# Rework of the down-projection operand preparation: weight-pair sums moved into an accumulating DMA, and the high/low splits of the activation blocks moved from the final phase into the up-projection loop

A Trainium2 kernel in Tile, reviewed for correctness before it was run.

## The reference

~~~python
import jax, jax.numpy as jnp
from jax import lax
import numpy as np
D_MODEL = 1024
BATCH = 1
SEQ = 512
DEPTH = 1
HEAD_DIM = 64
N_FOX_HEADS = 8
N_SB_HEADS = 8
FOX_WIDTH = N_FOX_HEADS * HEAD_DIM
SB_WIDTH = N_SB_HEADS * HEAD_DIM
IN_COLS = 3 * FOX_WIDTH + N_FOX_HEADS + 3 * SB_WIDTH + 2 * D_MODEL
D_FF = 2816
CONV_WIDTH = 3
Q_BLOCK = 128
LN_EPS = 1e-5
N_MOD = 6
DEEPNORM_ALPHA = (2.0 * DEPTH) ** 0.25
DEEPNORM_BETA = (8.0 * DEPTH) ** -0.25
ATTN_SCALE = HEAD_DIM ** -0.5
kernel_name = "fox_stickbreak_gated_hybrid_deepnorm_adaln"
def _split_points():
    cols = [FOX_WIDTH] * 3 + [N_FOX_HEADS] + [SB_WIDTH] * 3 + [D_MODEL] * 2
    return [int(v) for v in np.cumsum(cols)[:-1]]
def _layer_norm(x, g, b):
    xf = x.astype(jnp.float32)
    mu = jnp.mean(xf, axis=-1, keepdims=True)
    var = jnp.mean(jnp.square(xf - mu), axis=-1, keepdims=True)
    y = (xf - mu) * lax.rsqrt(var + LN_EPS)
    return (y * g.astype(jnp.float32) + b.astype(jnp.float32)).astype(x.dtype)
def _to_heads(t, n_heads):
    b, s, _ = t.shape
    return t.reshape(b, s, n_heads, HEAD_DIM).transpose(0, 2, 1, 3)
def _merge_heads(t):
    b, h, s, d = t.shape
    return t.transpose(0, 2, 1, 3).reshape(b, s, h * d)
def _blocks(t):
    b, h, s = t.shape[:3]
    nb = s // Q_BLOCK
    t = t.reshape((b, h, nb, Q_BLOCK) + t.shape[3:])
    return jnp.moveaxis(t, 2, 0)
def _unblocks(t):
    nb, b, h, qb, d = t.shape
    return jnp.moveaxis(t, 0, 2).reshape(b, h, nb * qb, d)
def _forgetting_attention(q, k, v, log_f):
    s_len = q.shape[2]
    cum = jnp.cumsum(log_f, axis=-1)
    kpos = jnp.arange(s_len)
    def block(args):
        qi, cqi, bi = args
        qpos = bi * Q_BLOCK + jnp.arange(Q_BLOCK)
        logits = (jnp.einsum('bhqd,bhkd->bhqk', qi, k).astype(jnp.float32) * ATTN_SCALE
                  + cqi[..., None] - cum[:, :, None, :])
        causal = kpos[None, :] <= qpos[:, None]
        logits = jnp.where(causal, logits, -jnp.inf)
        p = jax.nn.softmax(logits, axis=-1)
        return jnp.einsum('bhqk,bhkd->bhqd', p.astype(v.dtype), v)
    nb = s_len // Q_BLOCK
    out = lax.map(block, (_blocks(q), _blocks(cum), jnp.arange(nb, dtype=jnp.int32)))
    return _unblocks(out)
def _stick_breaking_attention(q, k, v):
    s_len = q.shape[2]
    kpos = jnp.arange(s_len)
    def block(args):
        qi, bi = args
        qpos = bi * Q_BLOCK + jnp.arange(Q_BLOCK)
        z = jnp.einsum('bhqd,bhkd->bhqk', qi, k).astype(jnp.float32) * ATTN_SCALE
        strict = kpos[None, :] < qpos[:, None]
        log_beta = jax.nn.log_sigmoid(z)
        log_one_minus = jnp.where(strict, jax.nn.log_sigmoid(-z), 0.0)
        rest = lax.cumsum(log_one_minus, axis=3, reverse=True) - log_one_minus
        a = jnp.where(strict, jnp.exp(log_beta + rest), 0.0)
        return jnp.einsum('bhqk,bhkd->bhqd', a.astype(v.dtype), v)
    nb = s_len // Q_BLOCK
    out = lax.map(block, (_blocks(q), jnp.arange(nb, dtype=jnp.int32)))
    return _unblocks(out)
def _causal_depthwise_conv(h, w, b):
    s_len = h.shape[1]
    hp = jnp.pad(h, ((0, 0), (CONV_WIDTH - 1, 0), (0, 0)))
    out = b
    for tap in range(CONV_WIDTH):
        out = out + hp[:, tap:tap + s_len, :] * w[tap]
    return out
def setup_inputs(seed: int = 0) -> dict:
    key = jax.random.key(seed)
    ks = jax.random.split(key, 17)
    f32 = jnp.float32
    d = D_MODEL
    nrm = lambda k, shape, s: jax.random.normal(k, shape, f32) * s
    return {
        "x": nrm(ks[0], (BATCH, SEQ, d), 1.0),
        "c": nrm(ks[1], (BATCH, d), 1.0),
        "w_ada": nrm(ks[2], (d, N_MOD * d), 0.1 * d ** -0.5),
        "b_ada": nrm(ks[3], (N_MOD * d,), 0.01),
        "w_in": nrm(ks[4], (d, IN_COLS), d ** -0.5),
        "b_forget": jnp.linspace(1.0, 5.0, N_FOX_HEADS, dtype=f32) + nrm(ks[5], (N_FOX_HEADS,), 0.1),
        "w_fox_proj": nrm(ks[6], (FOX_WIDTH, d), FOX_WIDTH ** -0.5),
        "w_sb_proj": nrm(ks[7], (SB_WIDTH, d), SB_WIDTH ** -0.5),
        "w_o": nrm(ks[8], (d, d), DEEPNORM_BETA * d ** -0.5),
        "ln1_g": 1.0 + nrm(ks[9], (d,), 0.02),
        "ln1_b": nrm(ks[10], (d,), 0.02),
        "w_up": nrm(ks[11], (d, 2 * D_FF), d ** -0.5),
        "conv_w": nrm(ks[12], (CONV_WIDTH, 2 * D_FF), CONV_WIDTH ** -0.5),
        "conv_b": nrm(ks[13], (2 * D_FF,), 0.01),
        "w_down": nrm(ks[14], (D_FF, d), DEEPNORM_BETA * D_FF ** -0.5),
        "ln2_g": 1.0 + nrm(ks[15], (d,), 0.02),
        "ln2_b": nrm(ks[16], (d,), 0.02),
    }
def reference(x, c, w_ada, b_ada, w_in, b_forget, w_fox_proj, w_sb_proj, w_o,
              ln1_g, ln1_b, w_up, conv_w, conv_b, w_down, ln2_g, ln2_b):
    for _ in range(DEPTH):
        mod = c @ w_ada + b_ada
        sh1, sc1, gt1, sh2, sc2, gt2 = [m[:, None, :] for m in jnp.split(mod, N_MOD, axis=-1)]
        u = x * (1.0 + sc1) + sh1
        proj = u @ w_in
        q_a, k_a, v_a, f_a, q_b, k_b, v_b, g_a, g_b = jnp.split(proj, _split_points(), axis=-1)
        log_f = jax.nn.log_sigmoid((f_a + b_forget).astype(jnp.float32)).transpose(0, 2, 1)
        y_fox = _merge_heads(_forgetting_attention(
            _to_heads(q_a, N_FOX_HEADS), _to_heads(k_a, N_FOX_HEADS), _to_heads(v_a, N_FOX_HEADS), log_f))
        y_sb = _merge_heads(_stick_breaking_attention(
            _to_heads(q_b, N_SB_HEADS), _to_heads(k_b, N_SB_HEADS), _to_heads(v_b, N_SB_HEADS)))
        merged = jax.nn.sigmoid(g_a) * (y_fox @ w_fox_proj) + jax.nn.sigmoid(g_b) * (y_sb @ w_sb_proj)
        attn_out = merged @ w_o
        x = _layer_norm(DEEPNORM_ALPHA * x + (1.0 + gt1) * attn_out, ln1_g, ln1_b)
        u2 = x * (1.0 + sc2) + sh2
        h = _causal_depthwise_conv(u2 @ w_up, conv_w, conv_b)
        h_gate, h_val = jnp.split(h, 2, axis=-1)
        ffn_out = (jax.nn.silu(h_gate) * h_val) @ w_down
        x = _layer_norm(DEEPNORM_ALPHA * x + (1.0 + gt2) * ffn_out, ln2_g, ln2_b)
    return x
_drawn_inputs = setup_inputs
def setup_inputs(seed=0):
    import zlib
    import numpy as np
    out = dict(_drawn_inputs(seed))
    spreads = {}
    factors = {'b_ada': 6.635,
     'ln1_g': 2.728,
     'ln1_b': 2.798,
     'conv_b': 8.0,
     'ln2_g': 2.859,
     'ln2_b': 2.858}
    for name, (base, spread) in spreads.items():
        noise = np.random.default_rng([zlib.crc32(name.encode()), seed]).standard_normal(out[name].shape)
        drawn = base * np.exp(spread * noise) if base else spread * noise
        out[name] = __import__('jax').numpy.asarray(drawn.astype(out[name].dtype))
    for name, factor in factors.items():
        out[name] = (out[name] * factor).astype(out[name].dtype)
    return out
~~~

## The kernel before

This version passed the check below.

Parts that the change does not touch are left out, as marked.

~~~python
from contextlib import ExitStack
import concourse.bass as bass
import concourse.tile as tile
from concourse import mybir
from concourse.masks import make_identity
from concourse._compat import with_exitstack
F32 = mybir.dt.float32
F32R = mybir.dt.float32r
BF16 = mybir.dt.bfloat16
AF = mybir.ActivationFunctionType
ALU = mybir.AluOpType
AX = mybir.AxisListType
PSUM = bass.MemoryType.PSUM
P = 128
T = 512
D = 1024
KT = D // P
NB = T // P
DFF = 2816
FT = DFF // P
FP = FT // 2
H = T // 2
NH = 8
ALPHA = 2.0 ** 0.25
EPS = 1e-5
NEG = -1.0e30
W1C = 904
NG = 5
PAIRS = [(1, p) for p in range(4)] + [(0, p) for p in range(4)]
TILES = [(c, p) for p in range(1, 8) for c in "qk"]
TILES += [("sb", j) for j in range(NG, KT)] + [("fox", j) for j in range(KT)]
NZ = 58
LOADS = 5
WBUFS = 3
AHEAD = 2
NSPLIT = 3
LATE = 6
EARLY = 2
WARM = 14
CUT = 5
FILL = (15, 18, 18), (11, 11, 11)
@with_exitstack
def layer_kernel(ctx: ExitStack, tc: tile.TileContext, out, xT, x, cT, crow, wa0, wa1, bcol, bgt, w1, wct, wv, bf,
                 wp, wo, lncol, lnrow, wup, cwb, wdp):
    nc = tc.nc
    ctx.enter_context(tc.manual_schedule(engines={nc.sync.engine}))
    V, S, G, PE = nc.vector, nc.scalar, nc.gpsimd, nc.tensor
    cons = ctx.enter_context(tc.tile_pool(name="cons", bufs=1))
    t13 = [tc.dram_tile([P, 1024], F32, name=f"t13_{p}") for p in range(FP)]
    wgt = [tc.dram_tile([P, 512], F32, name=f"wgt_{q}") for q in range(LATE)]
    stg = ctx.enter_context(tc.tile_pool(name="stg", bufs=1))
    pp = ctx.enter_context(tc.tile_pool(name="pp", bufs=8, space=PSUM))
    zp = ctx.enter_context(tc.tile_pool(name="zp", bufs=1))
    st0 = ExitStack()
    early = st0.enter_context(tc.tile_pool(name="early", bufs=1))
# ... lines 56 to 59 left out
    def bank():
        return pp.tile([P, 512], F32, name=nm("ps"), tag="ps")
    def paced(start, after):
        d = mybir.DependencyInfo(mybir.DependencyClass.Sync, mybir.DependencyReason.DATA)
        tc.add_manual_dep(start.ins, after.ins.name, d, reason="paced")
    def const(shape, dt, s):
        return cons.tile(shape, dt, name=s, tag=s)
    def fl(ap):
        return ap.bitcast(F32)
    def hi_of(o, i, scale=1.0):
        S.activation(o, i, AF.Copy, scale=scale)
    def lo_of(o, i, hi):
        return V.tensor_tensor(o, i, fl(hi), ALU.subtract)
    cbc = const([P, D], F32, "cbc")
    cbr = early.tile([1, 512], F32, name="cbr", tag="cbr")
# ... lines 75 to 79 left out
    warm = early.tile([P, 512], BF16, name="warm", tag="warm")
# ... lines 81 to 98 left out
    G.tensor_copy(dg[:, 384:512], ident)
    bfs = const([NH, 1], F32, "bfs")
    modc = const([P, 4, KT], F32, "modc")
    modr = const([P, 4, KT, 2], F32, "modr")
    def z(dt, s, shape=(P, 512)):
        return zp.tile(list(shape), dt, name=nm(s), tag="z", bufs=NZ)
    def mm3(ps, wh, wl, ah, al, first, last):
        PE.matmul(ps, wh, ah, start=first, stop=False)
        PE.matmul(ps, wh, al, start=False, stop=False)
        return PE.matmul(ps, wl, ah, start=False, stop=last)
    items = []
    state = {"load": 0, "proc": 0}
    def add_item(src, proc, cols=1024):
        items.append([src, proc, cols, None, None])
        return len(items) - 1
    def weights(i, ahead=AHEAD):
        while state["load"] < min(len(items), i + LOADS):
            it = items[state["load"]]
            it[3] = stg.tile([P, 1024], F32, name=nm("raw"), tag="raw", bufs=LOADS)
            c = 0
            for src in it[0] if isinstance(it[0], list) else [it[0]]:
                w = src.shape[-1]
                nc.sync.dma_start(it[3][:, c : c + w], src)
                c += w
            state["load"] += 1
            while state["proc"] <= state["load"] - LOADS:
                process()
        while state["proc"] < min(len(items), i + 1 + ahead):
            process()
        return items[i][4]
    def process():
        it = items[state["proc"]]
        if state["proc"] < EARLY:
            with tc.issue_after(state["k" if state["proc"] else "after"].ins):
                it[4] = it[1](it[3])
        else:
            it[4] = it[1](it[3])
        state["proc"] += 1
    def split_proc(r, cols=1024):
        h = stg.tile([P, 1024], F32R, name=nm("wh"), tag="wh", bufs=WBUFS)
        l = stg.tile([P, 1024], F32R, name=nm("wl"), tag="wl", bufs=WBUFS)
        state["hi"] = S.activation(h[:, 0:cols], r[:, 0:cols], AF.Copy)
        lo_of(l[:, 0:cols], r[:, 0:cols], h[:, 0:cols])
        return h, l
    uh, ul, w1s, mods = [], [], [], []
    grp = [bank() for _ in range(8)]
    pend = {}
    fpad = early.tile([P, KT, P], F32R, name="fpad", tag="fpad")
    G.memset(fl(fpad), 0.0)
# ... lines 148 to 154 left out
    def mod_col(w, col, wt):
        mod_sum(w, col, wt, slice(0, D), 0)
        b, o = bcols[:, w, col : col + 1], modc[:, w, col : col + 1]
        return V.tensor_tensor(o, modr[:, w, col, 0:1], b, ALU.add)
    def first_load(j):
        wa = [early.tile([P, D], F32, name=nm("wa"), tag="wa", bufs=5) for _ in range(2)]
        r = stg.tile([P, 1024], F32, name=nm("raw"), tag="raw", bufs=LOADS)
        xt = z(F32, "xt")
        if j == 0:
# ... lines 164 to 169 left out
            nc.sync.dma_start(r[:, 384:W1C], w1[j][:, 384:W1C])
        else:
            nc.sync.dma_start(wa[0], wa0[j, 0])
            nc.sync.dma_start(r[:, 0:W1C], w1[j])
# ... lines 174 to 179 left out
    def first_acc(j):
        wa = pend[j][0]
        if j == 0:
# ... lines 183 to 188 left out
            for q in range(2):
                raw = modr[:, q, j, :]
                state["modc"] = V.scalar_tensor_tensor(modc[:, q, j : j + 1], raw[:, 0:1], raw[:, 1:2], bcols[:, q, j : j + 1], ALU.add, ALU.add)
        else:
            mod_col(0, j, wa[0])
            state["modc"] = mod_col(1, j, wa[1])
    def first_split(j):
        r = pend[j][2]
        h = stg.tile([P, 1024], F32R, name=nm("wh"), tag="wh", bufs=WBUFS)
        l = stg.tile([P, 1024], F32R, name=nm("wl"), tag="wl", bufs=WBUFS)
        hi_of(h[:, 0:W1C if j else 384], r[:, 0:W1C if j else 384])
        pend[j][2:] = [h, l, r]
    def first_pad(j):
        h, l, r = pend[j][2:]
        if j == 0:
            hi_of(h[:, 384:W1C], r[:, 384:W1C])
            c = slice(384, W1C)
            lo_of(l[:, c], r[:, c], h[:, c])
        f = slice(W1C - NH, W1C)
        hi_of(fpad[:, j, 0:NH], r[:, f])
        lo_of(fpad[:, j, 64 : 64 + NH], r[:, f], h[:, f])
    def first_mod(j):
        wa, xt = pend[j][0:2]
# ... lines 212 to 214 left out
        if j:
            h, l, r = pend[j][2:]
            with tc.issue_after(state["modc"].ins):
                state["after"] = lo_of(l[:, 0:W1C], r[:, 0:W1C], h[:, 0:W1C])
            with tc.issue_after(u.ins):
                u = state["u"] = S.activation(xt, xt, AF.Identity, bias=sh, scale=sc)
            with tc.issue_after(state["after"].ins):
                state["after"] = lo_of(b, xt, a)
        else:
            h, l, r = pend[j][2:]
            ts = V.tensor_scalar(xt, xt, sc, sh, ALU.mult, ALU.add)
            with tc.issue_after(ts.ins):
                ts = lo_of(l[:, 0:384], r[:, 0:384], h[:, 0:384])
            with tc.issue_after(ts.ins):
                state["after"] = lo_of(b, xt, a)
        with tc.issue_after(u.ins), tc.issue_after(state["after"].ins):
            first_pad(j)
# ... lines 232 to 240 left out
    def first_mm(j, gs):
        ops = [(g, n, m) for g in gs for n, m in enumerate(first_ops(j, g))]
        if j < KT - 1:
            ops.sort(key=lambda o: o[1] + 3 * (o[0] == 7))
        for g, n, (w, u) in ops:
            PE.matmul(grp[g], w, u, start=j == 0 and n == 0, stop=j == KT - 1 and n == (1 if g == 7 else 2))
    for j in range(2):
        first_load(j)
# ... lines 249 to 251 left out
    for j in range(KT):
# ... lines 253 to 263 left out
        if j < KT - 1:
            first_mm(j, range(5, 8))
        else:
            first_mm(j, (2, 0, 1, 7, 3, 4, 5, 6))
    st0.close()
    st2 = ExitStack()
    att = st2.enter_context(tc.tile_pool(name="att", bufs=1, reuse_waits="tile"))
    OFS = ((0, 0), (2, 0), (0, 128), (1, 0))
    SEG = (((0, 128), (128, 512)), ((0, 512),), ((0, 256),))
    ptc = [[att.tile([P, 512], F32R, name=f"ptc{i}{e}", tag=f"ptc{i}{e}") for e in range(2)] for i in range(2)]
# ... lines 274 to 276 left out
    s2t = [att.tile([68, 512], F32R, name=f"s2_{i}", tag=f"s2_{i}") for i in range(4)]
    m2t = [att.tile([68, 512], F32R, name=f"m2_{i}", tag=f"m2_{i}") for i in range(4)]
# ... lines 279 to 283 left out
    chi = att.tile([NH, 2, 512], F32R, name="chi", tag="chi")
    fq = [z(F32, "fq", (NH, 512)) for i in range(2)]
    def forget_evac():
        S.activation(fq[0], grp[7][64 : 64 + NH, :], AF.Copy)
        V.scalar_tensor_tensor(fq[1], grp[7][0:NH, :], bfs, fq[0], ALU.add, ALU.add)
    def forget(after):
        with tc.issue_after(after.ins):
# ... lines 291 to 293 left out
        V.scalar_tensor_tensor(fq[1], fq[1], 0.0, fq[0], ALU.min, ALU.subtract)
        V.tensor_tensor_scan(fq[0], ones[0:NH, 0:1].broadcast_to([NH, 512]), fq[1], 0.0, ALU.mult, ALU.add)
        hi_of(chi[:, 0, :], fq[0])
        lo_of(chi[:, 1, :], fq[0], chi[:, 0, :])
        gated.append(True)
        for h in range(4):
# ... lines 300 to 314 left out
    def idx(br, h):
        return h if br == 1 else NH + h
    def q_evac(br, p, ps):
        for hh in range(2):
            h = 2 * p + hh
            r = slice(64 * hh, 64 * hh + 64)
            s1 = z(F32R, "s1")
            hi_of(s1[0:64, :], ps[r, :], 0.125)
            d = hd.setdefault((br, h), {})
            d["s1"] = s1
            if br == 0:
                s2 = s2t[slot_free(idx(br, h))]
                hi_of(s2[0:64, :], ps[r, :], 0.125)
                d["s2"] = s2
            else:
                d["s2"] = s1
        for hh in range(2):
# ... lines 332 to 334 left out
    def k_evac(br, p, ps):
        for hh in range(2):
            h = 2 * p + hh
            r = slice(64 * hh, 64 * hh + 64)
            m1 = z(F32R, "m1")
            hi_of(m1[0:64, :], ps[r, :])
            hi_of(m1[64:128, :], ps[r, :])
            d = hd.setdefault((br, h), {})
            d["m1"], d["m2"] = m1, m2t[slot_free(idx(br, h))]
        for hh in range(2):
            r = slice(64 * hh, 64 * hh + 64)
            d = hd[(br, 2 * p + hh)]
            state["k"] = lo_of(d["m2"][0:64, :], ps[r, :], d["m1"][0:64, :])
    def v_evac(br, j, half, ps):
        vv = z(F32R, "vv")
        v3 = vv.rearrange("s (p q d) -> s p q d", q=4, d=64)
        p3 = ps[:, half * 256 : (half + 1) * 256].rearrange("s (p q d) -> s p q d", q=2, d=64)
        hi_of(v3[:, :, 0::3, :], p3)
        lo_of(v3[:, :, 1:3, :], p3, v3[:, :, 0::3, :])
        vt[(br, j, half)] = vv
    def v_part(br, h, j):
# ... lines 356 to 358 left out
    def v_proc(r):
        h, l = split_proc(r)
        items[vfi[0]].append(state["hi"])
        return h, l
    def vgroup(br, q, n):
# ... lines 364 to 370 left out
        for k, j in kj:
# ... lines 372 to 376 left out
            if k == KT - 1:
                for half in range(2):
                    v_evac(br, j, half, ps[j])
            yield 3
    def proj(n, after):
        ps = bank()
        h, l = weights(n)
        for k in range(KT):
            c = slice(k * P, (k + 1) * P)
            mm3(ps, h[:, c], l[:, c], uh[k], ul[k], k == 0, k == KT - 1)
            yield 3
        after(ps)
    def stage_a(br, h):
# ... lines 390 to 410 left out
        if br == 0:
            sm = att.tile([P, 12], F32, name=nm("sm"), tag="sm", bufs=3)
# ... lines 413 to 418 left out
            for i in (0, 2, 1, 3):
                b, o = OFS[i]
                c = slice(o, o + (i + 1) * P)
                V.tensor_scalar_mul(pt[b][:, c], pt[b][:, c], sm[:, 8 + i : 9 + i])
        else:
            for b in (0, 2, 1):
                w = SEG[b][-1][1]
# ... lines 426 to 433 left out
        d["pt"] = pt
        scored.add(idx(br, h))
        if br == 0 and h + 4 < NH:
            decay_rows(h + 4)
        if br == 1 and h >= 4 and gated:
            decay_rows(h - 4)
    TRL = (((0, 0), (0, 1), (0, 2), (0, 3)), ((1, 1), (1, 2), (1, 3)), ((3, 3), (2, 2), (2, 3)))
    def stage_b(br, h):
# ... lines 442 to 445 left out
        for e, lst in enumerate(TRL):
            bk = bank()
            w = len(lst) * P
            for q, (j, i) in enumerate(lst):
                b, o = OFS[i]
# ... lines 451 to 459 left out
    AVL = ((0, 0, 0, 0, 512), (1, 1, 0, 128, 384), (2, 2, 256, 256, 256), (3, 2, 0, 256, 256))
    yf, yh, yl = {}, {}, {}
    def stage_c(br, h):
# ... lines 463 to 470 left out
        tmp = z(F32, "ytmp")
        a, b = (slice(0, 64), slice(64, 128)) if h % 2 == 0 else (slice(64, 128), slice(0, 64))
        S.activation(tmp[a, :], ps[b, :], AF.Copy)
        V.tensor_tensor(yf[p][a, :], ps[a, :], tmp[a, :], ALU.add)
        if h % 2 == 1:
            yh[p], yl[p] = z(F32R, "yh"), z(F32R, "yl")
            hi_of(yh[p], yf[p])
            lo_of(yl[p], yf[p], yh[p])
    def gt_tile(i):
        t = cons.tile([P, D], F32, name=f"gt{i}", tag="gt")
# ... lines 481 to 484 left out
    def ada_proc(n):
        def f(r):
# ... lines 487 to 494 left out
            for e in range(2):
                k = 2 * q + e
                if k > 0:
                    V.scalar_tensor_tensor(acc, r[:, e * 512 : (e + 1) * 512], cTs[:, k : k + 1], acc, ALU.mult, ALU.add)
        return f
    def ada_split(g, n):
        weights(n, 0)
        acc = ada_st[g]
        ah, al = z(F32R, "ach"), z(F32R, "acl")
        hi_of(ah, acc)
        lo_of(al, acc, ah)
        ada_st[g] = ah, al
        yield 0
    def ada_sum(g):
        ah, al = ada_st.pop(g)
        ps = bank()
        i = 0 if g < 2 else 1
        if gt[i] is None:
            gt[i] = gt_tile(i)
        PE.matmul(ps, onesr, ah, start=True, stop=False)
        PE.matmul(ps, onesr, al, start=False, stop=True)
        t = gt[i][:, (g % 2) * 512 : (g % 2 + 1) * 512]
        V.scalar_tensor_tensor(t, ps, 1.0, t, ALU.add, ALU.add)
        yield 4
    sg, ma, wps = {}, {}, {}
    def gate_after(br, j):
# ... lines 521 to 524 left out
    def bproj(br, j, n, after):
        ps = bank()
        h, l = weights(n)
        for q in range(4):
            c = slice(((j % 2) * 4 + q) * P, ((j % 2) * 4 + q + 1) * P)
            mm3(ps, h[:, c], l[:, c], yh[(br, q)], yl[(br, q)], q == 0, q == 3)
            yield 3
        m = sg.pop((br, j))
        V.tensor_tensor(m, ps, m, ALU.mult)
        after(m)
    woh, wol = [], []
    def wo_proc(r):
# ... lines 537 to 539 left out
        for e in range(2):
            c = slice(e * 512, (e + 1) * 512)
            hi_of(h[e], r[:, c])
            lo_of(l[e], r[:, c], h[e])
        woh.append(h)
        wol.append(l)
# ... lines 546 to 550 left out
    def wdc_proc(r):
        h = [z(F32R, "wdh") for _ in range(2)]
        l = [z(F32R, "wdl") for _ in range(2)]
        for e in range(2):
            c = slice(e * 512, (e + 1) * 512)
            state["last"] = S.activation(h[e], r[:, c], AF.Copy)
            lo_of(l[e], r[:, c], h[e])
        return h, l
    def split_cols(cols):
# ... lines 560 to 565 left out
    def add_ada(n=1):
        for _ in range(n):
            if skip[0]:
                skip[0] -= 1
            elif adas[0] < 24:
                add_item(wa1[adas[0]], ada_proc(adas[0]))
                adas[0] += 1
                if adas[0] in (4, 8):
                    stream.append((ada_split, (adas[0] // 4 - 1, len(items) - 1)))
                    sums.append([len(stream) + 3, adas[0] // 4 - 1])
    marks = {}
    seq = PAIRS
    def add_proj(n, after):
        stream.append((proj, (add_item(wct[TILES.index(n)], split_proc), after)))
        flush_sum(len(stream))
    def flush_sum(n):
        if sums and n >= sums[0][0]:
# ... lines 583 to 588 left out
    def add_pair(p):
        br, pr = seq[p]
        for c, ev in (("q", q_evac), ("k", k_evac)):
            if (c, p) in TILES:
                add_proj((c, p), lambda ps, ev=ev: ev(br, pr, ps))
                marks[(p, c)] = len(stream)
                add_ada(p > 1)
    def add_values(br, ada):
        for j in range(4):
            late = br == 0 and j == 2
            n = add_item(wv[br, j], v_proc if late else split_proc)
            if late:
                vfi.append(n)
            stream.append((vgroup, (br, j, n)))
            add_ada(ada)
    def add_gate(br, j):
        add_proj(("sb" if br == 1 else "fox", j), gate_after(br, j))
        add_ada()
    gb = list(range(NG, KT))
    add_pair(1)
    add_values(1, 1)
    marks["v1"] = len(stream)
    add_pair(2)
    add_gate(1, gb.pop(0))
    add_pair(3)
    add_gate(1, gb.pop(0))
    add_pair(4)
    marks["vf"] = len(stream) + 2
    add_values(0, 0)
    add_gate(1, gb.pop(0))
    add_pair(5)
    marks["y1"] = len(stream)
    bj = list(range(KT))
    for p, nb in (6, 3), (7, 5):
# ... lines 623 to 627 left out
    def merge(j):
        def f(m):
            G.tensor_tensor(m, m, ma[j], ALU.add)
            a, b = z(F32R, "mh"), z(F32R, "ml")
            hi_of(a, m)
            lo_of(b, m, a)
            mh.append(a)
            ml.append(b)
# ... lines 636 to 641 left out
    for j in range(3):
        add_gate(0, j)
    marks["y0"] = len(stream)
    flush_sum(1 << 30)
    for j in range(KT):
# ... lines 647 to 653 left out
    while wos[0] < KT:
        add_wo()
    last_wo = len(items) - 1
    cur = {"n": 0, "g": None}
    lim = [0]
# ... lines 659 to 689 left out
    for n, (b, h) in enumerate(heads):
        f1, f2, f3 = FILL[n // 8]
        if n + 2 < 16:
            if n == 6:
                fill_to(marks["vf"])
                forget(items[vfi[0]][5])
            if n % 2 == 0:
                fill_to(marks[(n // 2 + 1, "k")])
# ... lines 698 to 709 left out
        if n == 15:
            lim[0] = len(stream)
        fill(f3)
    fill(1 << 30)
    st2.close()
    st3 = ExitStack()
    u2p = st3.enter_context(tc.tile_pool(name="u2p", bufs=1, reuse_waits="tile"))
    u2h = u2p.tile([P, KT, 512], F32R, name="u2h", tag="u2h")
    u2l = u2p.tile([P, KT, 512], F32R, name="u2l", tag="u2l")
# ... lines 719 to 723 left out
    V.tensor_tensor(bm, lnc[:, 1, :], modc[:, 3, :], ALU.mult)
    V.tensor_tensor(bm, bm, modc[:, 2, :], ALU.add)
    epsc = const([P, 1], F32, "epsc")
    G.memset(epsc, EPS)
    def ln_stats(st):
        mv = cons.tile([P, 8], F32, name=nm("mv"), tag="mv", bufs=2)
# ... lines 730 to 734 left out
        V.scalar_tensor_tensor(t, y, y, v, ALU.mult, ALU.mult)
        V.scalar_tensor_tensor(y, t, -3.0, y, ALU.add, ALU.mult)
        return mv[:, 0:1], y
    def ln_row(n):
# ... lines 739 to 741 left out
        if n % 2 == 0:
            for e in range(2):
                S.activation(t[e], t[e], AF.Copy, scale=-0.5 * ALPHA)
        else:
            for e in range(2):
                S.activation(t[e], t[e], AF.Copy, scale=ALPHA)
# ... lines 748 to 766 left out
    def o_norm(i):
        xn, ps2 = o_st.pop(i)
        st = cons.tile([P, 2, 6], F32, name=nm("st"), tag="st", bufs=2)
        for e in range(2):
            ps = ps2[e]
            V.scalar_tensor_tensor(xn[e], xn[e], ALPHA, ps, ALU.mult, ALU.add)
            V.bn_stats(st[:, e, :], xn[e])
        mu, rs = ln_stats(st)
# ... lines 775 to 777 left out
    def o_turn(i):
        tb = slice(i * P, (i + 1) * P)
        xn = x1[i]
        pts = [bank(), bank()]
        ufs = [z(F32, "uf2"), z(F32, "uf2")]
        for e in range(2):
            for q in range(4):
                PE.transpose(pts[e][:, q * P : (q + 1) * P], xn[e][:, q * P : (q + 1) * P], ident)
        for q in range(4):
            c = slice(q * P, (q + 1) * P)
            S.activation(ufs[0][:, c], pts[0][:, c], AF.Identity, bias=bm[:, q : q + 1], scale=gm[:, q : q + 1])
            V.tensor_scalar(ufs[1][:, c], pts[1][:, c], gm[:, q + 4 : q + 5], bm[:, q + 4 : q + 5], ALU.mult, ALU.add)
        for e in range(2):
            uf = ufs[e].rearrange("p (a b) -> p a b", b=P)
            hi_of(u2h[:, 4 * e : 4 * e + 4, tb], uf)
            lo_of(u2l[:, 4 * e : 4 * e + 4, tb], uf, u2h[:, 4 * e : 4 * e + 4, tb])
    def o_x1(i, e):
        if not lnr:
            lnr.extend([ln_row(0), ln_row(1)])
        V.tensor_tensor(x1[i][e], x1[i][e], lnr[0][e], ALU.mult)
        V.tensor_tensor(x1[i][e], x1[i][e], lnr[1][e], ALU.add)
    def pair_proc(k):
        def f(r):
            b, d = items[k][4], [r[:, 0:512], r[:, 512:1024]]
            s = [b[:, 0:512], b[:, 512:1024]]
            V.tensor_tensor(s[0], s[0], s[1], ALU.add)
            V.tensor_tensor(s[1], s[1], d[0], ALU.add)
            V.tensor_tensor(d[0], d[0], s[0], ALU.add)
            V.tensor_tensor(d[1], d[1], d[0], ALU.add)
            w = wdc_proc(r)
            with tc.issue_after(state["last"].ins):
                S.dma_start(t13[pi.index((k, k + 1))], b)
            return w
        return f
    wui, wai, pi = [], {}, []
    def add_pair_items(p):
        k = add_item(wdp[p][:, 0:1024], lambda r: r)
        pi.append((k, add_item(wdp[p][:, 1024:2048], pair_proc(k))))
    for n in range(2 * FT):
        wui.append(add_item(wup[n], split_proc))
        if n % 4 == 3 and adas[0] < 32:
            add_item(wa1[adas[0]], ada_proc(adas[0]))
            wai[adas[0]] = len(items) - 1
            adas[0] += 1
        if n >= 5 and n % 4 == 1 and n < 2 * FT - 1:
            add_pair_items((n - 5) // 4)
        if 0 <= n - 2 * FT + LATE + 2 < LATE:
            q = n - 2 * FT + LATE + 2
            add_item(wdp[FP - LATE + q][:, 1024:1536], scale_proc(q), 512)
    ai, dci, cli, ci = [], [], [], []
    def add_late():
        if len(cli) < LATE:
            q = len(cli)
            cli.append(add_item([wgt[q], wdp[FP - LATE + q][:, 1536:2048]], wdc_proc))
    for p in range(FP):
        ai.append(add_item([wdp[p][:, 0:512], t13[p][:, 0:512]], split_proc))
        if p == 1:
            add_pair_items(FP - 1)
        if p in (3, 7):
            add_late()
    for p in range(0, FP, 2):
        ws = [t13[q][:, 512:1024] for q in range(p, min(p + 2, FP))]
        dci.append(add_item(ws, split_cols(512 * len(ws)), 512 * len(ws)))
        if p >= 2:
            add_late()
    for p in range(FP - LATE):
        ci.append(add_item(wdp[p][:, 1024:2048], split_proc))
    def up_mm(ps, h, l, ts):
        for k in range(KT):
            c = slice(k * P, (k + 1) * P)
            m = mm3(ps[:, ts], h[:, c], l[:, c], u2h[:, k, ts], u2l[:, k, ts], k == 0, k == KT - 1)
        return m
    weights(last_wo, 0)
    for ks in (range(CUT), range(CUT, KT)):
        for i in range(2):
            o_mm(i, ks)
            if ks[-1] == KT - 1:
                o_norm(i)
    for i in range(2, NB):
        o_mm(i, range(KT))
        o_norm(i)
        for t in ((0, 1), (2,))[i - 2]:
            o_turn(t)
    weights(wui[0], 0)
    bks = [bank() for n in range(NSPLIT)]
    for n in range(NSPLIT):
        wt = weights(wui[n], 1 if n + 1 < NSPLIT else 0)
        up_mm(bks[n], wt[0], wt[1], slice(0, 256))
        if n == NSPLIT - 2:
            o_turn(3)
    hs, ops, s4s = [], [], []
    lo, hi = slice(0, H), slice(H, T)
    top = [slice(i * P, (i + 1) * P) for i in range(2)]
    bot = [slice(H + i * P, H + (i + 1) * P) for i in range(2)]
    def blocks(e, o):
        g = z(F32, "sg1")
        if len(ops) % 2 == 0:
            s4s.append(z(F32, "sg4"))
        s4 = s4s[-1][:, lo if len(ops) % 2 == 0 else hi]
        ops.append([e, o, g, s4])
        V.tensor_tensor(g[:, lo], e[:, hi], e[:, lo], ALU.subtract)
        V.tensor_tensor(g[:, hi], o[:, lo], e[:, lo], ALU.subtract)
        V.tensor_tensor(e[:, lo], g[:, hi], e[:, hi], ALU.add)
        V.tensor_tensor(s4, o[:, hi], e[:, lo], ALU.subtract)
        yield
        fh, fo = z(F32R, "fh"), z(F32R, "fo")
        for d, t in ((lo, e), (hi, o)):
            hi_of(fh[:, d], t[:, lo])
            lo_of(fo[:, d], t[:, lo], fh[:, d])
        ops[-1] += [fh, fo]
        yield
    def product(ps, ah, al, bh, bl, first, last):
        PE.matmul(ps, ah, bh, start=first, stop=False)
        PE.matmul(ps, ah, bl, start=False, stop=False)
        return PE.matmul(ps, al, bh, start=False, stop=last)
    yz = []
    def early_products(p):
        if p == 0:
            yz.extend([[bank() for _ in range(2)] for _ in range(2)])
        h, l = weights(pi[p][1])
        fh, fo = ops[p].pop(4), ops[p].pop(4)
        for a, rows in enumerate((top, bot)):
            for i in range(2):
                product(yz[a][i], fh[:, rows[i]], fo[:, rows[i]], h[a], l[a], p == 0, p == FP - 1)
    hc = []
    for n in range(2 * FT):
        if n < NSPLIT:
            h, l = items[wui[n]][4]
            ps = bks[n]
            up_mm(ps, h, l, slice(256, 512))
        else:
            ps = bank()
            h, l = weights(wui[n], min(LOADS - 1, wui[min(n + 2, 2 * FT - 1)] - wui[n]))
            up_mm(ps, h, l, slice(0, 512))
            if n % 2 == 0 and 6 <= n < 22:
# ... lines 913 to 915 left out
            if n in (20, 33):
                g = 6 if n == 20 else 7
                list(ada_split(g, wai[4 * g + 3]))
            if n in (22, 34):
                list(ada_sum(6 if n == 22 else 7))
        t = z(F32, "cv")
        hc.append(t)
        S.activation(t, ps, AF.Identity, bias=cw[:, n, 3:4], scale=cw[:, n, 2:3])
        V.scalar_tensor_tensor(t[:, 1:], ps[:, 0:511], cw[:, n, 1:2], t[:, 1:], ALU.mult, ALU.add)
        V.scalar_tensor_tensor(t[:, 2:], ps[:, 0:510], cw[:, n, 0:1], t[:, 2:], ALU.mult, ALU.add)
        if n > 3:
            next(work, None)
        if n % 2 == 1:
            g, v = hc
            hc = []
            S.activation(g, g, AF.Silu)
            V.tensor_tensor(g, g, v, ALU.mult)
            hs.append(g)
            if n % 4 == 3:
                work = blocks(*hs)
                hs = []
                if n < 2 * FT - 1:
                    next(work)
    st3.close()
    fin = ctx.enter_context(tc.tile_pool(name="fin", bufs=1, reuse_waits="tile"))
    def fine(s):
        return fin.tile([P, 512], F32, name=nm(s), tag="fz", bufs=12)
    r = x1
    g0, g1 = gt[1][:, 0:512], gt[1][:, 512:1024]
    def half(w, e):
        return [t[:, e * 512 : (e + 1) * 512] for t in w]
    def gated(i, e, t, src, op=ALU.add):
        V.tensor_tensor(t, src, (g0, g1)[e], ALU.mult)
        V.tensor_tensor(r[i][e], r[i][e], t, op)
    def halves(a):
        t = z(F32R, "hv")
        hi_of(t[:, lo], a)
        lo_of(t[:, hi], a, t[:, lo])
        return t
    X, W = [[bank() for _ in range(2)] for _ in range(2)]
    def ready(p):
        g = ops[p][2]
        ops[p][0] = halves(ops[p][0][:, hi])
        gh, gl = z(F32R, "gh"), z(F32R, "gl")
        hi_of(gh, g)
        lo_of(gl, g, gh)
        ops[p][2] = gh, gl
    ready(0)
    for p in range(FP):
        ends = p == 0, p == FP - 1
        w = weights(ai[p])
        if p + 1 < FP:
            ready(p + 1)
        e, (gh, gl) = ops[p][0], ops[p][2]
        for i in range(2):
            product(X[i], e[:, top[i]], e[:, bot[i]], *half(w, 0), *ends)
        for i in range(2):
            m = product(W[i], gh[:, bot[i]], gl[:, bot[i]], *half(w, 1), *ends)
        next(work, None)
        if p == 2:
            early_products(FP - 1)
            y, z2 = [[fine(n) for _ in range(2)] for n in ("y", "z2")]
            for i in range(2):
                S.activation(y[i], yz[0][i], AF.Copy)
                S.activation(z2[i], yz[1][i], AF.Copy)
        if p == 8:
            lnr = []
            for i in range(2):
                t = fin.tile([P, D], F32, name=f"ln2_{i}", tag=f"ln2_{i}")
# ... lines 985 to 987 left out
    def change():
        for i in range(2):
            S.activation(p1[i], X1[i], AF.Copy)
        for i in range(2):
            V.tensor_tensor(u2[i], p1[i], y[i], ALU.subtract)
            V.tensor_tensor(y[i], u2[i], W1[i], ALU.add)
    X1, W1 = X, W
    Z = [bank() for _ in range(2)]
    wc = {}
    def stat_tile():
        return cons.tile([P, 3, 6], F32, name=nm("st"), tag="st3", bufs=2)
    def tail(i, st, pieces, eng):
        tb = slice(i * P, (i + 1) * P)
        mu, rs = ln_stats(st[:, 0 : len(pieces), :])
        for e, c0, c1 in pieces:
            c = slice(e * 512 + c0, e * 512 + c1)
            v = r[i][e][:, c0:c1]
            V.scalar_tensor_tensor(v, v, mu, lnr[0][:, c], ALU.subtract, ALU.mult)
        for e, c0, c1 in pieces:
            c = slice(e * 512 + c0, e * 512 + c1)
            v = r[i][e][:, c0:c1]
            V.scalar_tensor_tensor(v, v, rs, lnr[1][:, c], ALU.mult, ALU.add)
            eng.dma_start(out[tb, c], v)
    for n, k in enumerate(dci):
        w = weights(k)
        for a in range(2):
            p = 2 * n + a
            if p < FP:
                gh, gl = ops[p][2]
                for i in range(2):
                    m = product(Z[i], gh[:, top[i]], gl[:, top[i]], *half(w, a), p == 0, p == FP - 1)
                ops[p][1:] = [halves(ops[p][1][:, hi]), halves(ops[p][3])]
        if n == 0:
            change()
        if n == 2:
            S.activation(lnr[0], lnr[0], AF.Copy, scale=-0.5)
        if n in (3, 4):
            gated(n - 1, 0, p1[n - 3], p1[n - 3])
    X, W = [[bank() for _ in range(2)] for _ in range(2)]
    c22, u3 = [[fine(n) for _ in range(2)] for n in ("c22", "u3")]
    for i in range(2):
        V.tensor_tensor(c22[i], y[i], Z[i], ALU.add)
        V.tensor_tensor(u3[i], u2[i], Z[i], ALU.add)
    for i in range(2):
        gated(i, 1, c22[i], c22[i], ALU.subtract)
        V.tensor_tensor(u3[i], u3[i], z2[i], ALU.add)
        gated(i, 0, u3[i], u3[i])
    def first_rows(i):
        st = stat_tile()
        for e in range(2):
            V.bn_stats(st[:, e, :], r[i][e])
        tail(i, st, [(0, 0, 512), (1, 0, 512)], G)
    for p in range(FP - LATE):
        o, sp = ops[p][1:3]
        w = weights(ci[p])
        for i in range(2):
            product(X[i], o[:, top[i]], o[:, bot[i]], *half(w, 1), p == 0, False)
        for i in range(2):
            product(W[i], sp[:, top[i]], sp[:, bot[i]], *half(w, 0), p == 0, p == FP - LATE - 1)
        if p % 2 == 0 and p < 4:
            first_rows(p // 2)
    for q in range(LATE):
        wc[q] = weights(cli[q])
    for i in range(2):
        V.tensor_tensor(u2[i], W[i], y[i], ALU.subtract)
        gated(2 + i, 1, u2[i], u2[i])
    for i in range(2):
        st = stat_tile()
        pieces = [(0, 0, 512), (1, 0, 512)] if i == 0 else [(0, 0, 512), (1, 0, 256), (1, 256, 512)]
        for n, (e, c0, c1) in enumerate(pieces):
            ps = bank()[:, 0 : c1 - c0] if e else X[i]
            for q in range(LATE):
                t = ops[FP - LATE + q][2 - (e == 0)]
                product(ps, t[:, top[i]], t[:, bot[i]], wc[q][0][1 - e][:, c0:c1], wc[q][1][1 - e][:, c0:c1], e == 1 and q == 0, q == LATE - 1)
            v = r[2 + i][e][:, c0:c1]
            if e:
                V.tensor_tensor(v, v, ps, ALU.add)
            else:
                gated(2 + i, 0, p1[i], ps)
            V.bn_stats(st[:, n, :], v)
        tail(2 + i, st, pieces, nc.sync)
def _pack(inputs):
    import numpy as np
    a = {k: np.ascontiguousarray(v) for k, v in inputs.items()}
    c = np.ascontiguousarray
    w_in, w_ada = a["w_in"], a["w_ada"]
    wk = w_ada.reshape(KT, P, 6, D)
    r = {}
    r["xT"] = c(a["x"][0].T)
    r["x"] = a["x"][0]
    r["cT"] = c(a["c"][0].reshape(KT, P).T)
    r["crow"] = a["c"]
    wt = c(w_ada.T).reshape(6, KT, P, D)
    r["wa0"] = c(wt[0:2].transpose(1, 0, 2, 3))
    kf = wk[:, :, [2, 5]].reshape(4, 2, P, 2, 2, 512).transpose(3, 4, 0, 2, 1, 5).reshape(2, 8, P, D)
    r["wa1"] = c(np.concatenate([kf[0], wt[3], wt[4], kf[1]], axis=0))
    bm = a["b_ada"].reshape(6, KT, P)
    r["bcol"] = c(bm[[0, 1, 3, 4]].transpose(2, 0, 1))
    r["bgt"] = c(a["b_ada"].reshape(6, D)[[2, 5]])
    def col(kind, n):
        if kind in ("sb", "fox"):
            return (4104 if kind == "sb" else 3080) + n * P
        br, p = PAIRS[n]
        return 1544 * br + 512 * "qkv".index(kind) + p * P
# ... lines 1092 to 1107 left out
    r["cwb"] = c(cwb.transpose(3, 2, 1, 0).reshape(P, 2 * FT, 4))
    wd = a["w_down"].reshape(FP, 2, P, 2, 512)
    b11, b12, b21, b22 = [wd[:, m, :, n] for m in range(2) for n in range(2)]
    r["wdp"] = c(np.concatenate([b11, b12, b22, b21], axis=2))
    return r
_NAMES = ["xT", "x", "cT", "crow", "wa0", "wa1", "bcol", "bgt", "w1", "wct", "wv", "bf", "wp", "wo", "lncol", "lnrow",
          "wup", "cwb", "wdp"]
def kernel(**inputs):
    import concourse.bacc as _bacc
# ... lines 1117 to 1121 left out
    for n in _NAMES:
        v = packed[n]
        arrays[f"in_{n}"] = v
        args.append(nc.dram_tensor(f"in_{n}", v.shape, mybir.dt.from_np(v.dtype), kind="ExternalInput").ap())
    o = nc.dram_tensor("out_0", (T, D), F32, kind="ExternalOutput").ap()
# ... lines 1127 to 1131 left out
~~~

## The change

The change takes vector and scalar work off the final phase of the Strassen-style down projection. Two of the four weight additions per pair are done by a GpSimd DMA that adds `wdp[p][:, 512:1536]` onto the freshly loaded `wdp[p][:, 0:1024]`. The high/low splits of `e`, `o` and `s4`, formerly made in `ready` and in the `dci` loop, become two more steps of the `blocks` generator. They then run under the up-projection matmuls, and the later loops read finished operands from `ops[p]`.

~~~diff
--- before.py
+++ after.py
@@ -119,8 +119,10 @@
             for src in it[0] if isinstance(it[0], list) else [it[0]]:
                 w = src.shape[-1]
                 nc.sync.dma_start(it[3][:, c : c + w], src)
                 c += w
+            if len(it) > 5:
+                G.dma_start(it[3], it[5], accum_op=ALU.add)
             state["load"] += 1
             while state["proc"] <= state["load"] - LOADS:
                 process()
         while state["proc"] < min(len(items), i + 1 + ahead):
@@ -798,12 +800,9 @@
         V.tensor_tensor(x1[i][e], x1[i][e], lnr[1][e], ALU.add)
     def pair_proc(k):
         def f(r):
             b, d = items[k][4], [r[:, 0:512], r[:, 512:1024]]
-            s = [b[:, 0:512], b[:, 512:1024]]
-            V.tensor_tensor(s[0], s[0], s[1], ALU.add)
-            V.tensor_tensor(s[1], s[1], d[0], ALU.add)
-            V.tensor_tensor(d[0], d[0], s[0], ALU.add)
+            V.tensor_tensor(d[0], d[0], b[:, 0:512], ALU.add)
             V.tensor_tensor(d[1], d[1], d[0], ALU.add)
             w = wdc_proc(r)
             with tc.issue_after(state["last"].ins):
                 S.dma_start(t13[pi.index((k, k + 1))], b)
@@ -811,8 +810,9 @@
         return f
     wui, wai, pi = [], {}, []
     def add_pair_items(p):
         k = add_item(wdp[p][:, 0:1024], lambda r: r)
+        items[k].append(wdp[p][:, 512:1536])
         pi.append((k, add_item(wdp[p][:, 1024:2048], pair_proc(k))))
     for n in range(2 * FT):
         wui.append(add_item(wup[n], split_proc))
         if n % 4 == 3 and adas[0] < 32:
@@ -868,8 +868,13 @@
     hs, ops, s4s = [], [], []
     lo, hi = slice(0, H), slice(H, T)
     top = [slice(i * P, (i + 1) * P) for i in range(2)]
     bot = [slice(H + i * P, H + (i + 1) * P) for i in range(2)]
+    def halves(a):
+        t = z(F32R, "hv")
+        hi_of(t[:, lo], a)
+        lo_of(t[:, hi], a, t[:, lo])
+        return t
     def blocks(e, o):
         g = z(F32, "sg1")
         if len(ops) % 2 == 0:
             s4s.append(z(F32, "sg4"))
@@ -884,8 +889,12 @@
         for d, t in ((lo, e), (hi, o)):
             hi_of(fh[:, d], t[:, lo])
             lo_of(fo[:, d], t[:, lo], fh[:, d])
         ops[-1] += [fh, fo]
+        yield
+        ops[-1][0:2] = [halves(e[:, hi]), halves(o[:, hi])]
+        yield
+        ops[-1][3] = halves(s4)
         yield
     def product(ps, ah, al, bh, bl, first, last):
         PE.matmul(ps, ah, bh, start=first, stop=False)
         PE.matmul(ps, ah, bl, start=False, stop=False)
@@ -946,17 +955,11 @@
         return [t[:, e * 512 : (e + 1) * 512] for t in w]
     def gated(i, e, t, src, op=ALU.add):
         V.tensor_tensor(t, src, (g0, g1)[e], ALU.mult)
         V.tensor_tensor(r[i][e], r[i][e], t, op)
-    def halves(a):
-        t = z(F32R, "hv")
-        hi_of(t[:, lo], a)
-        lo_of(t[:, hi], a, t[:, lo])
-        return t
     X, W = [[bank() for _ in range(2)] for _ in range(2)]
     def ready(p):
         g = ops[p][2]
-        ops[p][0] = halves(ops[p][0][:, hi])
         gh, gl = z(F32R, "gh"), z(F32R, "gl")
         hi_of(gh, g)
         lo_of(gl, g, gh)
         ops[p][2] = gh, gl
@@ -1015,9 +1018,8 @@
             if p < FP:
                 gh, gl = ops[p][2]
                 for i in range(2):
                     m = product(Z[i], gh[:, top[i]], gl[:, top[i]], *half(w, a), p == 0, p == FP - 1)
-                ops[p][1:] = [halves(ops[p][1][:, hi]), halves(ops[p][3])]
         if n == 0:
             change()
         if n == 2:
             S.activation(lnr[0], lnr[0], AF.Copy, scale=-0.5)
@@ -1037,9 +1039,9 @@
         for e in range(2):
             V.bn_stats(st[:, e, :], r[i][e])
         tail(i, st, [(0, 0, 512), (1, 0, 512)], G)
     for p in range(FP - LATE):
-        o, sp = ops[p][1:3]
+        o, sp = ops[p][1], ops[p][3]
         w = weights(ci[p])
         for i in range(2):
             product(X[i], o[:, top[i]], o[:, bot[i]], *half(w, 1), p == 0, False)
         for i in range(2):
@@ -1056,9 +1058,9 @@
         pieces = [(0, 0, 512), (1, 0, 512)] if i == 0 else [(0, 0, 512), (1, 0, 256), (1, 256, 512)]
         for n, (e, c0, c1) in enumerate(pieces):
             ps = bank()[:, 0 : c1 - c0] if e else X[i]
             for q in range(LATE):
-                t = ops[FP - LATE + q][2 - (e == 0)]
+                t = ops[FP - LATE + q][3 if e else 1]
                 product(ps, t[:, top[i]], t[:, bot[i]], wc[q][0][1 - e][:, c0:c1], wc[q][1][1 - e][:, c0:c1], e == 1 and q == 0, q == LATE - 1)
             v = r[2 + i][e][:, c0:c1]
             if e:
                 V.tensor_tensor(v, v, ps, ALU.add)
~~~

## The check

The check is the build for the chip, then a run in the instruction-level simulator with its race detector on. The run must end, and the outputs must be finite and agree with the reference within bounds. The ways it can end:

A. it passes
B. a data race: two accesses to the same memory (SBUF, PSUM or DRAM) that nothing orders, a PSUM bank conflict among them
C. a semaphore race: a wait that different increments can meet, or an increment or clear that is not ordered with a wait and can change what the wait sees
D. deadlock or hang: instructions wait on each other for ever, whether the build finds the cycle, the simulator stops, or the run times out
E. NaN or inf turns up in an output or on the way
F. wrong values: finite, but they differ from the reference by more than the check allows
G. a read of memory that was never written or still holds another tile's data, or an access out of bounds
H. the build refuses the kernel: no space, an operand or instruction that the hardware rules do not allow, or a check of the builder such as low-precision accumulation
I. the chip stops the program with an error

## The review, before the run

**Accumulating DMA.** The load writes `[b11, b12]` and the DMA adds `[b12, b22]`, which gives `b11+b12` and `b12+b22`. These equal the old `s[0]` and `s[1]`, and `d[0]`, `d[1]` follow unchanged. Both DMAs write the tracked tile `it[3]`, so Tile orders load, accumulate and readers. The Trainium skill's DMA page ties accumulation to GpSimd, and the code issues it there; fp32 to fp32 needs no cast.

**`len(it) > 5`.** `v_proc` also appends a sixth field, but only at processing time, after that item's load test. Pair items get their field before any `weights` call can load them. Safe.

**Generator steps.** `blocks` starts at n=4p+3 and takes its three further steps at n=4p+4, 4p+5 and 4p+6, before the next `ops.append`. So `ops[-1]` names the right entry. For p=10 the four steps fall in trips 0 to 3 of the `ai` loop, and `early_products(FP - 1)` pops fields 4 and 5 in trip 2 without moving fields 0 to 3. Safe.

**Indices and numerics.** `ops[p]` ends as `[hv_e, hv_o, (gh, gl), hv_s4]`. Reads at 1 and 3 match, and `3 if e else 1` matches the old choice. The source halves are not rewritten after their split. Values are the same up to rounding.

**PSUM.** No bank or accumulation flag changes.

**Slots of tag `z` (NZ = 58).** This deserves the least trust. `s4` used to be half of a shared `sg4` tile, so eleven blocks held 6 slots. `halves(s4)` takes a full slot per block, and these now live from the up loop to the end: 11 slots, five more. `hv_e` and `hv_o` merely replace `e` and `o`.

The definition of `x1` is hidden. It needs eight [P, 512] tiles until the end, and `z` (116 KiB), `stg` (44 KiB) and `u2p` (32 KiB) leave too little room for 16 KiB elsewhere. They are taken as `z` tiles.

Old count when `ready(7)` writes `gl7`, in trip 6:
- `x1` 8, `o` 11, `s4` 6
- two late `wdc_proc` results (`p in (3, 7)`) 8
- `gh/gl` 0–6: 14, `g` 7–10: 4
- `e` 6–10: 5, `gh7` 1

That is 57, and `gl7` makes exactly 58. The pool was sized to the tile.

The new count at the same write is 62 held, with `gl7` the 63rd. Work that does not need `gl7` may run ahead: each X product frees one `hv_e`.
- X(6), X(7), X(8) and X(9) can run, because `ai[7]`, `ai[8]` and `ai[9]` fit the three `wh` slots once W(6) has released `ai[6]`.
- X(10) needs the `wh` of `ai[10]`. All three slots are held by `ai[7]` to `ai[9]` until W(7), W(8) and W(9) have read them.
- W(7) reads `gl7` in `PE.matmul(ps, al, bh, ...)`.

What remains is `x1` 8 + `hv_o` 11 + `hv_s4` 11 + late weights 8 + `gh/gl` 14 + `g` 4 + `gh7` 1 + `hv_e10` 1 = 58. `gl7` needs a 59th slot, and `g7` is released only after `gl7` is written.

No other holder can let go:
- `gh0`/`gl0` wait for Z(0), whose `dci[0]` weights come after `ai[10]`, by the hidden `split_cols`, apparently in the same `wh` tag.
- The late weights, `hv_o` and `hv_s4` are read only after that.
- `x1` is held for the output rows.

The cycle is `gl7` → slot → X(10) → `wh` slot → W(7) → `gl7`. Even apart from it, the end of the `ai` loop would hold 8+11+11+22+8 = 60 tiles. The build's slot allocation should find this before any simulation.

Earlier points are tight but pass. `fo` of block 10 can wait for X(2), and the first late weights can wait for `early_products(10)`, which frees six.

Chances: A 13%, B 3%, C 1%, D 74%, E 1%, F 2%, G 2%, H 4%, I 0%.
Forecast: D.

## The result

The version deadlocked.

~~~text
DeadlockException: Deadlock detected!
Tile wh_1192_6393 (needed by I-6395, InstActivation from kernel.py::142) is waiting for a slot of tag 'wh' of pool 'stg' (bufs=3); all of that tag's slots are held by wh_1172_6313, wh_1184_6363, wh_1190_6389.
Tile gl_1182_6345 (needed by I-6347, InstTensorTensor from kernel.py::72) is waiting for a slot of tag 'z' of pool 'zp' (bufs=58); all of that tag's slots are held by gh_1118_6114, gh_1125_6129, gh_1134_6165, gh_1149_6212, gh_1160_6261, gh_1169_6294, gh_1174_6317, gh_1181_6344, gl_1119_6115, gl_1126_6130, gl_1135_6166, gl_1150_6213, gl_1161_6262, gl_1170_6295, gl_1175_6318, hv_1005_5460, hv_1032_5602, hv_1041_5662, hv_1065_5801, hv_1076_5867, hv_1101_6009, hv_1110_6070, hv_1151_6228, hv_1152_6231, hv_1162_6277, hv_784_4180, hv_800_4256, hv_825_4396, hv_833_4456, hv_859_4597, hv_867_4657, hv_89 [cut]
Tile raw_1210_6465 (needed by I-6466, InstDMACopy from kernel.py::121) is waiting for a slot of tag 'raw' of pool 'stg' (bufs=5); all of that tag's slots are held by raw_1183_6360, raw_1188_6383, raw_1189_6386, raw_1196_6417, raw_1201_6440.
If the tiles on a line above must be live at the same time, raise bufs= for their tag or give some of them another tag.
  line 1129, in kernel: with _tile.TileContext(nc) as tc:
~~~

## The repair

A later version passed the same check. Against the failing version:

~~~diff
--- before.py
+++ after.py
@@ -887,20 +887,18 @@
         yield
         fh, fo = z(F32R, "fh"), z(F32R, "fo")
         for d, t in ((lo, e), (hi, o)):
             hi_of(fh[:, d], t[:, lo])
             lo_of(fo[:, d], t[:, lo], fh[:, d])
         ops[-1] += [fh, fo]
         yield
         ops[-1][0:2] = [halves(e[:, hi]), halves(o[:, hi])]
         yield
-        ops[-1][3] = halves(s4)
-        yield
     def product(ps, ah, al, bh, bl, first, last):
         PE.matmul(ps, ah, bh, start=first, stop=False)
         PE.matmul(ps, ah, bl, start=False, stop=False)
         return PE.matmul(ps, al, bh, start=False, stop=last)
     yz = []
     def early_products(p):
         if p == 0:
             yz.extend([[bank() for _ in range(2)] for _ in range(2)])
         h, l = weights(pi[p][1])
@@ -960,18 +958,20 @@
     def ready(p):
         g = ops[p][2]
         gh, gl = z(F32R, "gh"), z(F32R, "gl")
         hi_of(gh, g)
         lo_of(gl, g, gh)
         ops[p][2] = gh, gl
     ready(0)
     for p in range(FP):
         ends = p == 0, p == FP - 1
+        if p:
+            ops[p - 1][3] = halves(ops[p - 1][3])
         w = weights(ai[p])
         if p + 1 < FP:
             ready(p + 1)
         e, (gh, gl) = ops[p][0], ops[p][2]
         for i in range(2):
             product(X[i], e[:, top[i]], e[:, bot[i]], *half(w, 0), *ends)
         for i in range(2):
             m = product(W[i], gh[:, bot[i]], gl[:, bot[i]], *half(w, 1), *ends)
         next(work, None)
@@ -981,18 +981,19 @@
             for i in range(2):
                 S.activation(y[i], yz[0][i], AF.Copy)
                 S.activation(z2[i], yz[1][i], AF.Copy)
         if p == 8:
             lnr = []
             for i in range(2):
                 t = fin.tile([P, D], F32, name=f"ln2_{i}", tag=f"ln2_{i}")
                 paced(G.dma_start(t, lnrow[2 + i : 3 + i, :].broadcast_to([P, D])), m)
                 lnr.append(t)
+    ops[FP - 1][3] = halves(ops[FP - 1][3])
     p1, u2 = [[fine(n) for _ in range(2)] for n in ("p1", "u2")]
     def change():
         for i in range(2):
             S.activation(p1[i], X1[i], AF.Copy)
         for i in range(2):
             V.tensor_tensor(u2[i], p1[i], y[i], ALU.subtract)
             V.tensor_tensor(y[i], u2[i], W1[i], ALU.add)
     X1, W1 = X, W
     Z = [bank() for _ in range(2)]
~~~

## Which parts matter

Each of these was run through the same check:

- only the part of the repair at lines 896 to 897 (from `ops[-1][3] = halves(s4)`) of the failing version: was refused by the build ("IndexError: slice (Some(256), Some(384), None) for dimension 1 is out of range [0, 256] for [128, 256] /   line 1128, in kernel: layer_kernel(tc, o, *args) /   line 1046, in layer_kernel: product(W[i], sp[:, top[i]], sp[:, bot[i]], *half(w, 0), p == 0, p == FP - LATE - 1)")
- only the part of the repair at lines 969 to 969 (from `w = weights(ai[p])`) of the failing version: was refused by the build ("AssertionError: activation free size mismatch: AP[0] has 256 elements per partition, AP[1] has 512 elements per partition /   line 1132, in kernel: layer_kernel(tc, o, *args) /   line 970, in layer_kernel: ops[p - 1][3] = halves(ops[p - 1][3])")
- only the part of the repair at lines 990 to 990 (from `p1, u2 = [[fine(n) for _ in range(2)] for n in ("p1", "u2")]`) of the failing version: was refused by the build ("AssertionError: activation free size mismatch: AP[0] has 256 elements per partition, AP[1] has 512 elements per partition /   line 1131, in kernel: layer_kernel(tc, o, *args) /   line 990, in layer_kernel: ops[FP - 1][3] = halves(ops[FP - 1][3])")
- the repair without its part at lines 896 to 897 (from `ops[-1][3] = halves(s4)`) of the failing version: was refused by the build ("AssertionError: activation free size mismatch: AP[0] has 256 elements per partition, AP[1] has 512 elements per partition /   line 1133, in kernel: layer_kernel(tc, o, *args) /   line 970, in layer_kernel: ops[p - 1][3] = halves(ops[p - 1][3])")
- the repair without its part at lines 969 to 969 (from `w = weights(ai[p])`) of the failing version: was refused by the build ("IndexError: slice (Some(256), Some(384), None) for dimension 1 is out of range [0, 256] for [128, 256] /   line 1129, in kernel: layer_kernel(tc, o, *args) /   line 1047, in layer_kernel: product(W[i], sp[:, top[i]], sp[:, bot[i]], *half(w, 0), p == 0, p == FP - LATE - 1)")
- the repair without its part at lines 990 to 990 (from `p1, u2 = [[fine(n) for _ in range(2)] for n in ("p1", "u2")]`) of the failing version: was refused by the build ("IndexError: slice (Some(256), Some(384), None) for dimension 1 is out of range [0, 256] for [128, 256] /   line 1130, in kernel: layer_kernel(tc, o, *args) /   line 1063, in layer_kernel: product(ps, t[:, top[i]], t[:, bot[i]], wc[q][0][1 - e][:, c0:c1], wc[q][1][1 - e][:, c0:c1], e == 1 and q == 0, q == LATE - 1)")

## Why

**The fault.** The lines are `ops[-1][3] = halves(s4)` and its extra step in `blocks`. Before the change, two blocks shared one `sg4` tile, so the `s4` data of eleven blocks held 6 slots of tag `z` through the `ai` loop. After it, each block has its own `hv` tile, all made by trip 3 of that loop and read only in the last phases: 11 slots. `NZ` stayed at 58.

**Reading the message.** It lists eight `gh` and seven `gl` holders, and the waiter `gl_1182` follows `gh_1181`. In the printed code only `ready` makes these, in order, so the waiter is the `gl` of `ready(7)`, in trip 6.

`hv_1151` and `hv_1152`, next to each other after `gl_1150` of `ready(3)`, are the `e` and `o` halves of block 10, made in trip 2. `hv_1101` is listed without `hv_1100`. By the same pairing it is block 9's `o`, so block 9's `e` half was already released. X products had run ahead, up to X(9).

Counting `weights` calls with `AHEAD = 2`, `wh_1172` is `ai[7]` (trip 5), `wh_1184` is `ai[8]` (trip 7), and `wh_1190` and `wh_1192` are `ai[9]` and `ai[10]` (trip 8).

**The cycle, in code order.**
- Trip 2 writes block 10's `e` half, a `z` slot that X(10) in trip 10 would release.
- Trip 5 splits `ai[7]`, whose `wh` slot W(7) in trip 7 would release.
- Trip 6 wants a slot for the `gl` of `ready(7)`, which W(7) reads. All 58 are taken.
- Trip 8 wants a `wh` slot for `ai[10]`, which X(10) reads. All three are taken.

So `gl` waits for X(10), X(10) for the split of `ai[10]`, that split for W(7), and W(7) for `gl`. The `raw` line follows from it: `raw_1183`, loaded in trip 7, is the raw tile of `ai[10]` and cannot be released before its split.

**The arithmetic.** The holders are 15 `gh`/`gl` tiles, 23 `hv` tiles (11 `o`, 11 `s4`, one `e`), 4 `g`, 8 late weights and 8 of `x1`: 58. The printed list shows the 15 and 16 whole `hv` names before it is cut. The rest is counted from code, and the place of `x1` in `z` is inferred.

**The repair.** It takes the `s4` split out of `blocks`, does block p−1's in trip p, and does the last after the loop. At the `gl` of `ready(7)` only blocks 0–5 are split (6 `hv`) and three `sg4` tiles remain: 9 slots instead of 11. By the same count the 59th tile becomes the 57th. Each later split comes in code after the X product that frees an `e` half. `NZ` and the values are unchanged, so the overlapping lifetimes are really reduced and the check is not merely silenced.

The three parts are one move. Every run of a part was refused on shapes (256 against 512 elements, or a slice past column 256), because `s4` was then left unsplit for some block or split twice. Those runs say nothing separate about the deadlock.

The accumulating DMA, `pair_proc`, the `len(it) > 5` test, the early split of `e` and `o`, and the changed indices all stay in the passing version. None of them needed repair.

**Not settled.** The cut tail of the holder list, and whether raising `NZ` alone would fit in SBUF (not run).

## On a chip

The fault never reaches a chip: the tool message shows `DeadlockException` raised at `with _tile.TileContext(nc) as tc:`, while the kernel is being built, so there is no program to run. What a program forced past this point would do is shown nowhere.

## The review in hindsight

The review chose the right letter and the right mechanism. The deciding step was to count the holders of tag `z` at one write, `gl7`, let the X products run ahead as far as the three `wh` slots allow, and find 58 still held. The message bears out the tile (`gl_1182`, after eight `gh`), the stalled `wh` with three holders, and the release of block 9's `e` half while block 10's stays.

One sentence was wrong: "Even apart from it, the end of the `ai` loop would hold 8+11+11+22+8 = 60 tiles." It assumes that no Z product runs before the loop ends. By the same count the repaired version also reaches 60 there (10 `hv` and one `sg4` for `s4`), and it passes. Once W(8) releases a `wh` slot (the tag that the hidden `split_cols` appears to use), `weights(ai[9])` lets `dci[0]` be split, and Z(0) and Z(1) can release four `gh`/`gl` tiles early. The review had allowed X to run ahead but did not allow the same to Z.

"The pool was sized to the tile" was an inference that no run shows.

## What to carry to other kernels

When a split or copy is moved earlier, count the slots of its tag at every first write between the new place and the last read, and look for packed tiles that become one full tile each: here two blocks had shared one `sg4` tile. A total above `bufs` is not yet a deadlock, since later work may run ahead and release slots. Follow that work until it stops at another tag's slots, and see whether that stop leads back to the waiter. Making the copy just after another tile of the same tag is released can keep the count down without more buffers; the count has to be made again there.
